# A change to a kernel

A Trainium2 kernel in raw Bass. Each change is traced through the code before it is run; then its result is given, and at the end why.

## The inputs

From the reference program:

~~~python
D_MODEL = 1024
BATCH = 1
SEQ = 1024
DEPTH = 1
MIX_WIDTH = D_MODEL
PLE_DIM = 256
DA_WIDTH = MIX_WIDTH // 2
DA_HEADS = 4
DA_V_DIM = DA_WIDTH // DA_HEADS
DA_HEAD_DIM = DA_V_DIM // 2
ROT_DIM = DA_HEAD_DIM // 4
ROPE_THETA = 500000.0
Q_BLOCK = 128
HG_WIDTH = MIX_WIDTH - DA_WIDTH
HG_HEADS = 4
HG_KEY_DIM = HG_WIDTH // HG_HEADS
HG_VAL_DIM = HG_WIDTH // HG_HEADS
CHUNK = 64
D_FF = 2816
CONV_WIDTH = 3
EPS = 1e-6
IN_SPLIT_SIZES = (
    DA_HEADS * 2 * DA_HEAD_DIM,
    DA_HEADS * 2 * DA_HEAD_DIM,
    DA_HEADS * DA_V_DIM,
    HG_HEADS * HG_KEY_DIM,
    HG_HEADS * HG_KEY_DIM,
    HG_HEADS * HG_KEY_DIM,
    HG_HEADS * HG_VAL_DIM,
    HG_HEADS * HG_VAL_DIM,
)
IN_COLS = sum(IN_SPLIT_SIZES)
IN_SPLIT_POINTS = tuple(int(c) for c in np.cumsum(IN_SPLIT_SIZES)[:-1])
HEAD_DIM = 64
CONV_HEADS = 4
ATTN_HEADS = 8
SGU_HEADS = 4
CONV_W = CONV_HEADS * HEAD_DIM
ATTN_W = ATTN_HEADS * HEAD_DIM
SGU_W = SGU_HEADS * HEAD_DIM
D_MIX = CONV_W + ATTN_W + SGU_W
def setup_inputs(seed=0):
    out = dict(first_inputs(seed))
    for name, value in second_inputs(seed + 1).items():
        if name != "x":
            out[name + "_2"] = value
    return out
def setup_inputs(seed=0):
    import zlib
    import numpy as np
    out = dict(_drawn_inputs(seed))
    spreads = {}
    factors = {'lam_q1': 64.0,
     'hg_lb_gamma': 3.104,
     'ffn_conv_b': 5.149,
     'norm_ple_g': 6.537,
     'q_norm_g_2': 5.144,
     'k_norm_g_2': 7.132,
     'sgu_norm_g_2': 6.376,
     'sgu_b_2': 4.696,
     'norm3_g_2': 36.358}
    for name, (base, spread) in spreads.items():
        noise = np.random.default_rng([zlib.crc32(name.encode()), seed]).standard_normal(out[name].shape)
        drawn = base * np.exp(spread * noise) if base else spread * noise
        out[name] = jnp.asarray(drawn.astype(out[name].dtype))
    for name, factor in factors.items():
        out[name] = (out[name] * factor).astype(out[name].dtype)
    return out
~~~

## The kernel

This version passes the check below. Parts that the changes do not touch are left out, as marked.

~~~python
from contextlib import ExitStack
import numpy as np
import concourse.bass as bass
from concourse import mybir
F32 = mybir.dt.float32
F32R = mybir.dt.float32r
I32 = mybir.dt.int32
ALU = mybir.AluOpType
ACT = mybir.ActivationFunctionType
AX_X = mybir.AxisListType.X
P = 128
T = 1024
HALF = 512
KT = 8
# ... lines 15 to 20 left out
HEADS = 4
# ... lines 22 to 24 left out
LAMBDA_INIT = 0.2
# ... lines 26 to 35 left out
NVEC = _at
DER = {}
# ... lines 38 to 40 left out
    DER[_name] = _at
    _at += _n
NDER = _at
U_DA = 0
U_HG = U_DA + 3 * HEADS
# ... lines 46 to 87 left out
Q_MIX, Q_FFN, Q_PLE, Q_1, Q_2, Q_3 = range(0, 6 * KT, KT)
# ... lines 89 to 91 left out
def half_no(u, hf):
    return 2 * u + hf + 1
SEGS = [seg for j in range(KT) for seg in
        ([(j, HALF * (j // 4), P * (j % 4 + 1), True)] + ([(j, 0, HALF, False)] if j >= 4 else []))]
NSEG = len(SEGS)
def filling(u0, n, slots, nk=KT, first=0, end=None):
    steps = [(u, hf, k) for u in range(u0, u0 + n) for hf in range(2) for k in range(nk)][first:end]
    return [steps[i * len(steps) // slots:(i + 1) * len(steps) // slots] for i in range(slots)]
# ... lines 100 to 106 stand in the diff
    parts = filling(*hg_fill(h), 2 * LEVELS + 4 + 3)
    slots = []
    for i in range(2 * LEVELS + 4):
        n = 2 if i in (1, 7, 13) else 1
# ... lines 111 to 121 left out
def bass_two_blocks(nc, io):
    ctx = ExitStack()
    with ctx:
# ... lines 125 to 127 left out
        def sem(name):
            return ctx.enter_context(nc.semaphore(name))
        KB = 1024
        a_hi = at("a_hi", (KT, T), 0, F32R)
        a_lo = at("a_lo", (KT, T), 32 * KB, F32R)
# ... lines 133 to 136 left out
        w_raw = at("w_raw", (2, T), 160 * KB)
        w_hi = at("w_hi", (2, T), 168 * KB, F32R)
        w_lo = at("w_lo", (2, T), 176 * KB, F32R)
        rstd = at("rstd", T, 184 * KB)
        TMP = 188 * KB
        pad_a = at("pad_a", (2, 1032), TMP)
        sq = at("sq", (2, 1032), TMP)
        c_buf = at("c_buf", T, TMP + 8256)
        ss = at("ss", T, TMP + 8256 + 4096)
        CST = TMP + 8256 + 8192
        ident = at("ident", P, CST)
        cst = at("cst", 8, CST + 512)
        vec = at("vec", NVEC, CST + 544)
        VEC_END = CST + 544 + (4 * NVEC + 31) // 32 * 32
        der = at("der", NDER, VEC_END)
# ... lines 152 to 156 left out
        one = cst[:, 0:1]
        blk2 = cst[:, 1:3]
        invf = cst[:, 4:5]
# ... lines 160 to 163 left out
        dq = [at("dq_even", (2, T), S0), at("dq_odd", (2, T), 144 * KB)]
# ... lines 165 to 169 left out
        dqz = [at("dqz0", T, S0 + 28 * KB, F32R), at("dqz1", T, S0 + 36 * KB, F32R)]
        dv = at("dv", T, S0 + 8 * KB)
# ... lines 172 to 176 left out
        sinm = at("sinm", T, S0 + 44 * KB)
        swapm = at("swapm", P, S0 + 48 * KB)
        ang = at("ang", T, S0 + 49 * KB)
        ang2 = at("ang2", 64, S0 + 53 * KB)
        posi = at("posi", 64, S0 + 57 * KB, mybir.dt.int32)
        turn_ = [at("turn_sin", 64, S0 + 58 * KB), at("turn_cos", 64, S0 + 58 * KB + 256),
                 at("turn_neg", 64, S0 + 58 * KB + 512)]
        hq = [at("hq_even", T, S0), at("hq_odd", T, TMP)]
        hz = [[at("hzf_even", T, S0 + 4 * KB), at("hzb_even", T, S0 + 8 * KB)],
# ... lines 186 to 230 left out
        fss = at("fss", (2, T), S0 + 48 * KB)
        ps = ctx.enter_context(nc.psum_tensor("ps", [P, 8, HALF], F32))
        def banks(a, n=2):
# ... lines 234 to 239 stand in the diff
        w_split = sem("w_split")
        acc_full = sem("acc_full")
        acc_free = sem("acc_free")
# ... lines 243 to 245 left out
        h_hi = sem("h_hi")
        h_lo = sem("h_lo")
        sq_ready = sem("sq_ready")
        ss_ready = sem("ss_ready")
        st_sum = sem("st_sum")
        st_var = sem("st_var")
# ... lines 252 to 260 left out
        pos_in = sem("pos_in")
        ang_ready = sem("ang_ready")
        cs_ready = sem("cs_ready")
# ... lines 264 to 267 left out
        z_clear = sem("z_clear")
        z_in = sem("z_in")
        swap_dma = sem("swap_dma")
        der_ready = sem("der_ready")
        lam_mm = sem("lam_mm")
        lam_exp = sem("lam_exp")
        swapped = sem("swapped")
        qk_ready = sem("qk_ready")
        v_tr = sem("v_tr")
        v_ready = sem("v_ready")
        scored = sem("scored")
# ... lines 279 to 328 left out
        lam_ready = sem("lam_ready")
        g_ready = sem("g_ready")
# ... lines 331 to 339 left out
        qk_low = sem("qk_low")
        e_mm = sem("e_mm")
        e_out = sem("e_out")
# ... lines 343 to 356 stand in the diff
                sp_.dma_start(rope[order].rearrange("f (b t) -> (f b) t", t=64), turn_[order][:, :]
                              ).then_inc(cs_out, 16)
            sp_.wait_ge(cs_clear, 2)
            sp_.wait_ge(cs_out, 48)
            for n, m, r in ((2, sinm, 0), (0, sinm, 8), (2, sinm, 64), (0, sinm, 72), (1, cosm, 0),
                            (1, cosm, 8), (1, cosm, 64), (1, cosm, 72)):
                sp_.dma_start(m[r:r + 8, :], rope[n]).then_inc(cs_in, 16)
            def swap_rows(h, i):
                t = 1 - i
                sp_.wait_ge(acc_free, half_no(U_DA + 3 * h + i, 1))
                if i:
# ... lines 368 to 398 stand in the diff
                    sp_.wait_ge(w_split, u - 1)
                    sp_.dma_start(w_raw[:, s, 0:cols[s]],
                                  src[bass.ds(2 * i + s, 1), :, 0:cols[s]].rearrange("u p n -> (u p) n")
                                  ).then_inc(w_in[s], 16)
# ... lines 403 to 409 stand in the diff
                sp_.wait_ge(w_split, u - 1)
                sp_.dma_start(w_raw[:, u % 2, 0:HALF], io["w_out"][k]).then_inc(w_in[u % 2], 16)
                if k == 1:
                    sp_.wait_ge(acc_full, half_no(U_OUT - 1, 1))
                    for j in range(KT):
                        sp_.dma_start(xpart[j][:, :], io["x"][:, j, :]).then_inc(x_in[j], 16)
            for gi, n in enumerate(GROUPS1):
                weights(f"w_gu{gi}", U_GU[gi], 2 * n)
                if gi == len(GROUPS1) - 1:
                    sp_.wait_ge(acc_full, half_no(U_DN[-2] + KT - 1, 1))
                    sp_.dma_start(p_raw[:, :, :], io["p"]).then_inc(p_in, 16)
# ... lines 421 to 424 left out
            for gi, n in enumerate(GROUPS2):
                weights(f"w_f1{gi}", U_F1[gi], n)
                if gi == len(GROUPS2) - 1:
                    sp_.wait_ge(acc_full, half_no(U_F2[-2] + KT - 1, 1))
                    sp_.dma_start(p_raw[:, :, :], io["p2"]).then_inc(p_in, 16)
                weights(f"w_f2{gi}", U_F2[gi], KT, (n * P, n * P))
            weights("w_ple2", U_PLE2, NE + KT)
            sp_.wait_ge(out_done, 16 * KT)
        @block.gpsimd
        def _(pool):
            pool.memset(der[:, DER["zero"]:DER["zero"] + 1], 0.0).then_inc(der_ready, 1)
            pool.wait_ge(der_ready, 1)
            zero = der[:, DER["zero"]:DER["zero"] + 1]
            pool.memset(sinm[:, :], 0.0).then_inc(cs_clear, 1)
            pool.memset(cosm[:, :], 1.0).then_inc(cs_clear, 1)
            for m in range(2):
                pool.memset(dqz[m][:, :].bitcast(F32), 0.0).then_inc(z_clear, 1)
            def split(u0, n, cols=(T, T)):
                def one_unit(u, s, turn, first):
                    if not first:
                        pool.wait_ge(w_in[s], 16 * (turn + 1))
                        pool.wait_ge(acc_full, half_no(u - 2, 1))
                        nc.gpsimd.tensor_tensor(w_hi[:, s, 0:cols[s]], w_raw[:, s, 0:cols[s]],
                                                zero.to_broadcast([P, cols[s]]), ALU.add).then_inc(w_hi_done, 1)
                    pool.wait_ge(w_hi_done, u + 1)
                    nc.gpsimd.tensor_tensor(w_lo[:, s, 0:cols[s]], w_raw[:, s, 0:cols[s]],
                                            w_hi[:, s, 0:cols[s]].bitcast(F32), ALU.subtract).then_inc(w_split, 1)
# ... lines 452 to 472 left out
        def _(pe):
            mm = nc.tensor.matmul
            def k_step(u, hf, k, s, hi, lo, nk, bank=None, free=None):
                bank = hf if bank is None else bank
                if k == 0 and hf == 0:
                    pe.wait_ge(w_split, u + 1)
                if k == 0 and free is not None:
                    pe.wait_ge(acc_free, free)
                elif k == 0 and bank == hf and not (isinstance(u, int) and half_no(u, hf) <= 2):
                    pe.wait_ge(acc_free, half_no(u, hf) - 2)
                cols = slice(hf * HALF, hf * HALF + HALF)
                wh, wl = w_hi[:, s, k * P:(k + 1) * P], w_lo[:, s, k * P:(k + 1) * P]
                mm(ps[:, bank, :], wh, hi[:, k, cols], start=(k == 0), stop=False)
                mm(ps[:, bank, :], wh, lo[:, k, cols], start=False, stop=False)
                last = mm(ps[:, bank, :], wl, hi[:, k, cols], start=False, stop=(k == nk - 1))
                if k == nk - 1:
                    last.then_inc(acc_full, 1)
                return last
            def gemm_half(u, hf, s, hi, lo, nk, wait_k=None, first=0, end=None):
                for k in range(first, nk if end is None else end):
                    if wait_k:
                        wait_k(k)
                    k_step(u, hf, k, s, hi, lo, nk)
# ... lines 496 to 507 left out
            def gated_half(u, hf, k):
                if k == 0 and hf == 0:
                    pe.wait_ge(w_split, u + 1)
                if k == 0:
                    pe.wait_ge(acc_free, half_no(u, hf) - 2)
# ... lines 513 to 519 left out
            def gemm(u, s, hi, lo, nk, wait_k=None):
                gemm_half(u, 0, s, hi, lo, nk, wait_k)
# ... lines 522 to 556 left out
            def transposes(src, bank, done):
                for c in range(KT):
                    last = nc.tensor.transpose(ps[:, bank + c // 4, (c % 4) * P:(c % 4 + 1) * P],
                                               src[:, c * P:(c + 1) * P], ident[:, :])
                last.then_inc(done, 1)
            def normed_units(n, q0, u0, ss_count):
                for k in range(KT - 1):
                    pe.wait_ge(h_lo, q0 + k + 1)
                    k_step(u0, 0, k, 0, a_hi, a_lo, KT, 2)
                for k in range(KT - 1):
                    if k == 3:
                        pe.wait_ge(ss_ready, ss_count)
                        st_sums(ss, one, 1)
                    k_step(u0, 1, k, 0, a_hi, a_lo, KT, 3)
                pe.wait_ge(h_lo, q0 + KT)
                for hf in range(2):
                    k_step(u0, hf, KT - 1, 0, a_hi, a_lo, KT, 2 + hf)
                st_bcast(n, 1, 5)
# ... lines 575 to 592 stand in the diff
            for k in range(2, KT):
                k_step(2, 0, k, 0, a_hi, a_lo, KT, 4)
            def scores(h, qt, m):
                g = KT * h + qt
                t = slice(qt * P, (qt + 1) * P)
                if g:
                    pe.wait_ge(exp_done, 2 * (g - 1) + m + 1)
                for hf in range(2):
                    mm(ps[:, 2 + 2 * m + hf, :], dqs[h % 2][m][:, t], dkk[h % 2][m][:, hf * HALF:(hf + 1) * HALF],
                       start=True, stop=False)
                for hf in range(2):
                    last = mm(ps[:, 2 + 2 * m + hf, :], dqz[m][:, t], dkl[h % 2][:, hf * HALF:(hf + 1) * HALF],
                              start=False, stop=True)
                last.then_inc(scored, 1)
            def turn_weights(h, qt, r):
# ... lines 608 to 611 left out
                for c in range(4):
                    last = nc.tensor.transpose(ps[:, 6, c * P:(c + 1) * P],
                                               de0[:, g % 2, (4 * r + c) * P:(4 * r + c + 1) * P],
                                               ident[:, :])
                last.then_inc(w_tr, 1)
            def weigh(h, qt):
# ... lines 618 to 620 left out
                for c in range(KT):
                    if c % 4 == 0:
                        pe.wait_ge(wt_ready, 2 * g + c // 4 + 1)
                    last = mm(ps[:, 7, (qt % 4) * P:(qt % 4 + 1) * P], dvt[:, c, :],
                              dwt[:, c // 4, (c % 4) * P:(c % 4 + 1) * P], start=(c == 0),
                              stop=(c == KT - 1))
                last.then_inc(o_mm, 1)
            def values_turned(h):
# ... lines 629 to 644 stand in the diff
                pe.wait_ge(qk_low, 2 * h + 2)
                pe.wait_ge(z_in, 32 * (h + 1))
                if h == 0:
                    pe.wait_ge(qk_ready, 2)
                for qt in range(KT):
                    scores(h, qt, 0)
                    fill(slots[3 * qt])
                    if qt == 0:
# ... lines 653 to 657 left out
                        if h:
                            pe.wait_ge(o_sq, h)
                            st_sums(ang, one, 1)
# ... lines 661 to 678 left out
            for h in range(HEADS):
                u = U_HG + 5 * h
                slots = hg_slots(h) if h + 1 < HEADS else out_fill()
                add = fill if h + 1 < HEADS else fill_out
# ... lines 683 to 687 left out
                pe.wait_ge(acc_free, half_no(u + 3, 1))
# ... lines 689 to 730 left out
                if h + 1 == HEADS:
                    pe.wait_ge(acc_free, half_no(U_OUT + 5, 1))
# ... lines 733 to 965 left out
        def _(dve):
            tt = nc.vector.tensor_tensor
            ts = nc.vector.tensor_scalar
            stt = nc.vector.scalar_tensor_tensor
            steps = [0]
            def step(ins):
                ins.then_inc(dve_step, 1)
                steps[0] += 1
                dve.wait_ge(dve_step, steps[0])
            def col(name, j=0, n=1):
                return vec[:, bass.ds(VEC[name] + j, n)]
            def dcol(name, j=0, n=1):
                return der[:, bass.ds(DER[name] + j, n)]
            def leave(u, dst, first=0, bank=0):
                for hf in range(2):
                    dve.wait_ge(acc_full, half_no(u, hf))
                    tt(dst[:, first + hf * HALF:first + (hf + 1) * HALF], ps[:, bank + hf, :],
                       rstd[:, hf * HALF:(hf + 1) * HALF], ALU.mult).then_inc(acc_free, 1)
            def leave_half(u, hf, dst, bank=None):
                dve.wait_ge(acc_full, half_no(u, hf))
                tt(dst[:, hf * HALF:(hf + 1) * HALF], ps[:, hf if bank is None else bank, :], rstd[:, hf * HALF:(hf + 1) * HALF],
                   ALU.mult).then_inc(acc_free, 1)
# ... lines 988 to 990 left out
            def prep(q, k, gain, xk):
                dve.wait_ge(h_hi, q + k + 1)
                stt(a_lo[:, k, :], xk, gain, a_hi[:, k, :].bitcast(F32), ALU.mult,
                    ALU.subtract).then_inc(h_lo, 1)
                dve.wait_ge(sq_ready, q + k + 1)
                if q + k:
                    dve.wait_ge(ss_ready, q + k)
                tt(ss[:, :], ss[:, :], sq[:, k % 2, 0:T], ALU.add).then_inc(ss_ready, 1)
            def st_inverse(n, ncols, scale):
                dve.wait_ge(st_sum, n + 1)
                ts(sm[:, 1, 0:ncols], ps[:, 7, 0:ncols], scale, EPS, ALU.mult, ALU.add).then_inc(st_var, 1)
                dve.wait_ge(st_root, n + 1)
                nc.vector.reciprocal(sm[:, 3, 0:ncols], sm[:, 2, 0:ncols]).then_inc(st_inv, 1)
            def da_inverse(h):
                n = N_DA + h
                s1 = dsum[:, h % 2, 0, :]
                step(stt(deps[:, :], s1, EPS, s1, ALU.mult, ALU.mult))
                dve.wait_ge(st_sum, n + 1)
                stt(sm[:, 1, 0:8], ps[:, 7, 0:8], 1.0 / P, deps[:, :], ALU.mult, ALU.add).then_inc(st_var, 1)
            def da_root(h):
# ... lines 1011 to 1025 stand in the diff
                step(ts(w, w, MAGIC, None, ALU.add))
                step(ts(w, w, MAGIC, None, ALU.subtract))
                step(stt(dst, w, -TURN[0], a, ALU.mult, ALU.add))
                for part in TURN[1:]:
# ... lines 1030 to 1053 stand in the diff
                stt(a_lo[:, k, :], x[:, k, :], col("norm_mix", k), a_hi[:, k, :].bitcast(F32), ALU.mult,
# ... lines 1055 to 1068 stand in the diff
                step(nc.vector.reduce_max(rows[:, m, 0:1], banks(2 + 2 * m), AX_X))
                if g:
                    dve.wait_ge(exp_done, 2 * (g - 1) + m + 1)
                ts(rows[:, m, 1:2], rows[:, m, 0:1], -0.125, None, ALU.mult).then_inc(max_ready, 1)
            def combine(h, qt):
# ... lines 1074 to 1076 left out
                step(nc.vector.reciprocal(rows[:, r, 5:6], dsum[:, h % 2, 1, qt:qt + 1]))
                step(stt(rows[:, r, 6:7], rows[:, r, 5:6], dcol("neg_lam"), dsum[:, h % 2, 0, qt:qt + 1],
                         ALU.mult, ALU.mult))
                stt(de0[:, r, :], de1[:, :], rows[:, r, 6:7], de0[:, r, :], ALU.mult,
                    ALU.add).then_inc(w_ready, 1)
# ... lines 1082 to 1088 stand in the diff
            def rotate(h, t, part):
                qk, other = dq[h % 2][0:80, t, :], ang[0:80, :]
                if part == 0:
                    dve.wait_ge(swap_dma, 64 * (2 * (h - 1) + 2 - t))
                    step(tt(other, other, sinm[0:80, :], ALU.mult))
                elif part == 1:
                    step(tt(qk, qk, cosm[0:80, :], ALU.mult))
                else:
                    tt(qk, qk, other, ALU.add).then_inc(qk_ready, 1)
                    dve.wait_ge(qk_ready, 2 * h + 2 - t)
            def low(h, t, m):
                dve.wait_ge(qk_high, 4 * h + 2 * (1 - t) + m + 1)
                r, o = slice(64 * m, 64 * m + 64), slice(64 * (1 - m), 64 * (1 - m) + 64)
                hi = (dkk if t else dqs)[h % 2][m][r, :].bitcast(F32)
                ins = tt(dkl[h % 2][r, :] if t else dqs[h % 2][m][o, :], dq[h % 2][r, t, :], hi, ALU.subtract)
                if m:
                    ins.then_inc(qk_low, 1)
            def da_norm(h, bank):
                dve.wait_ge(st_bc, N_DA + h + 1)
                stt(mix[:, h, :], mix[:, h, :], dcol("subln"), banks(bank), ALU.mult,
# ... lines 1109 to 1125 stand in the diff
                    if qt == 1 and h:
                        da_root(h - 1)
                    row_max(h, qt, 0)
                    if qt == 1 and h:
                        da_norm(h - 1, 6)
                    row_max(h, qt, 1)
                    if qt == 0 and h:
                        da_inverse(h - 1)
# ... lines 1134 to 1155 stand in the diff
            def hg_norm(h, bank):
                dve.wait_ge(st_bc, N_HG + h + 1)
                step(stt(mix[:, HEADS + h, :], mix[:, HEADS + h, :], col("hgn"), banks(bank), ALU.mult,
# ... lines 1159 to 1161 left out
            def mix_low(k, lo, hi):
                dve.wait_ge(f_hi, F_MIX + k + 1)
                tt(lo, mix[:, k, :], hi.bitcast(F32), ALU.subtract).then_inc(f_lo, 1)
            def add_part(slot):
                for u, hf in finished(slot, HEADS):
                    k, c = u - U_OUT, slice(hf * HALF, (hf + 1) * HALF)
                    dve.wait_ge(acc_full, half_no(u, hf))
                    dve.wait_ge(x_in[k], 32)
                    tt(xpart[k][:, c], ps[:, out_bank(k, hf), :], xpart[k][:, c], ALU.add).then_inc(acc_free, 1)
            for h in range(HEADS):
                u = U_HG + 5 * h
                hqh, hzh = hq[h % 2], hz[h % 2]
                o = (h + 1) % 2
                next_ = [hq[o][:, :], hz[o][0][:, :], hz[o][1][:, :]]
# ... lines 1176 to 1198 left out
                tt(hatt[:, :], hk[:, 0, :], hk[:, 1, :], ALU.add).then_inc(ksum_ready, 1)
# ... lines 1200 to 1455 left out
            for p in range(HEADS):
# ... lines 1457 to 1467 left out
                if p + 1 < HEADS:
                    next_ = [sk[(p + 1) % 2][:, 0, :], sk[(p + 1) % 2][:, 1, :]]
                else:
                    next_ = [cc[:, j, :] for j in range(3)]
# ... lines 1472 to 1479 left out
            def short_conv(j):
                dve.wait_ge(acc_free, half_no((U_CV1 if j else U_CV) + 2, 1))
# ... lines 1482 to 1487 left out
            def gate_bias(j):
                dve.wait_ge(gs_mm, j + 1)
                for hh in range(2):
                    r = slice(64 * hh, 64 * hh + 64)
                    tt(chunks(mix[r, 6 + j, :], P), banks(4 + 2 * hh)[r, :].rearrange("p (n t) -> p n t", t=P),
                       gb[r, j, :].rearrange("p (o t) -> p o t", o=1).to_broadcast([64, KT, P]),
                       ALU.add).then_inc(g_done, 1)
# ... lines 1495 to 1507 left out
            tt(gw[:, :, :], gw[:, :, :], gmask[:, :].rearrange("p (o t) -> p o t", o=1)
               .to_broadcast([P, 4, P]), ALU.mult).then_inc(gw_ready, 1)
# ... lines 1510 to 1531 left out
            dve.wait_ge(ss_ready, Q_2 + KT)
            dve.wait_ge(rstd_ready, 5)
            def hidden2(u, s, f, fi):
# ... lines 1535 to 1539 left out
                dve.wait_ge(acc_free, half_no(u, 1))
                stt(pad_a[:, s, 0:T], c_buf[:, :], 0.0, c_buf[:, :], ALU.max, ALU.mult).then_inc(fx_ready, 1)
# ... lines 1542 to 1558 left out
        def _(act):
            def av(out, in_, f, **kw):
                return nc.scalar.activation(out, in_, f, **kw)
            steps = [0]
            def step(ins):
                ins.then_inc(act_step, 1)
                steps[0] += 1
# ... lines 1566 to 1572 stand in the diff
                return der[:, DER[name] + j:DER[name] + j + n]
            def prep(q, k, gain, xk):
                av(a_hi[:, k, :], xk, ACT.Copy, scale=gain).then_inc(h_hi, 1)
                if q + k >= 2:
                    act.wait_ge(ss_ready, q + k - 1)
                av(sq[:, k % 2, 0:T], xk, ACT.Square).then_inc(sq_ready, 1)
            def st_sqrt(n, ncols):
                act.wait_ge(st_var, n + 1)
                av(sm[:, 2, 0:ncols], sm[:, 1, 0:ncols], ACT.Sqrt).then_inc(st_root, 1)
# ... lines 1582 to 1609 stand in the diff
                if m == 0 and g >= 2:
                    act.wait_ge(w_tr, 2 * (g - 1))
                if m == 1 and g:
                    act.wait_ge(w_ready, g)
                av(de1[:, :] if m else de0[:, g % 2, :], banks(2 + 2 * m), ACT.Exp, scale=0.125,
                   bias=rows[:, m, 1:2], accum_out=dsum[:, h % 2, m, qt:qt + 1]).then_inc(exp_done, 1)
            def turned(h, qt, r):
# ... lines 1617 to 1620 left out
                av(dwt[:, r, :], ps[:, 6, :], ACT.Copy).then_inc(wt_ready, 1)
                if r == 1 and qt == 3:
                    output_half(h, 0)
            def output_half(h, hf):
                act.wait_ge(o_mm, KT * h + 4 * hf + 4)
                av(mix[:, h, hf * HALF:(hf + 1) * HALF], ps[:, 7, :], ACT.Copy).then_inc(o_out, 1)
            def high_q(h, m):
                act.wait_ge(qk_ready, 2 * h + 2)
                r = slice(64 * m, 64 * m + 64)
                av(dqs[h % 2][m][r, :], dq[h % 2][r, 0, :], ACT.Copy).then_inc(qk_high, 1)
            def high_k(h, m):
                act.wait_ge(qk_ready, 2 * h + 1)
                r, o = slice(64 * m, 64 * m + 64), slice(64 * (1 - m), 64 * (1 - m) + 64)
                av(dkk[h % 2][m][o, :], dq[h % 2][r, 1, :], ACT.Copy)
                av(dkk[h % 2][m][r, :], dq[h % 2][r, 1, :], ACT.Copy).then_inc(qk_high, 1)
            def value_rows(h):
                act.wait_ge(v_tr, h + 1)
                if h:
                    act.wait_ge(o_mm, KT * h)
                av(dvt[:, :, :], banks(4).rearrange("p (c e) -> p c e", c=KT), ACT.Copy).then_inc(v_ready, 1)
            for m in range(2):
# ... lines 1642 to 1647 stand in the diff
                    for m in range(2):
                        exps(h, qt, m)
                        if qt:
# ... lines 1651 to 1664 stand in the diff
                if h:
                    act.wait_ge(st_sum, N_DA + h)
                av(ang[:, :], mix[:, h, :], ACT.Square).then_inc(o_sq, 1)
            act.dma_start(hmask[:, :, :], io["hmask"]).then_inc(hmask_in, 16)
            def mix_high(k, hi):
                act.wait_ge(mix_ready, k + 1)
                act.wait_ge(acc_full, half_no(U_OUT - 1, 1))
                av(hi, mix[:, k, :], ACT.Copy).then_inc(f_hi, 1)
            for h in range(HEADS):
                u = U_HG + 5 * h
                hzh = hz[h % 2]
                for d in range(2):
                    act.wait_ge(acc_free, half_no(u + 1 + d, 1))
                    av(hf_[:, d, :], hzh[d][:, :], ACT.Sigmoid).then_inc(sig_done, 1)
                    av(hk[:, d, :], hzh[d][:, :], ACT.Sigmoid, scale=-1.0).then_inc(sig_done, 1)
                st_sqrt(N_HG + h - 1, 8)
                act.wait_ge(v_tr, HEADS + h + 1)
                av(hvt[:, :, :], banks(2).rearrange("p (c e) -> p c e", c=KT), ACT.Copy).then_inc(v_ready, 1)
                for l in range(LEVELS):
                    for g in range(2):
# ... lines 1685 to 1689 left out
                        av(hkd_flat[:, g * HALF:(g + 1) * HALF].rearrange("p (n h t) -> p n h t", h=2, t=hs),
                           halves(hk, l, g * HALF, HALF), ACT.Copy).then_inc(k_joined, 1)
# ... lines 1692 to 1696 left out
                for d in range(2):
# ... lines 1698 to 1700 left out
                    av(hkd[:, :, :], banks(2).rearrange("p (c e) -> p c e", c=KT),
                       ACT.Copy).then_inc(kdt_ready, 1)
                act.wait_ge(acc_free, half_no(u + 4, 1))
                av(hg[:, :], hg[:, :], ACT.Silu).then_inc(silu_done, 1)
                act.wait_ge(ho_mm, h + 1)
                av(mix[:, HEADS + h, :], banks(6), ACT.Copy).then_inc(ho_out, 1)
                act.wait_ge(ho_out, h + 1)
                av(hkd_flat, mix[:, HEADS + h, :], ACT.Square).then_inc(o_sq, 1)
            st_sqrt(N_HG + HEADS - 1, 8)
            def rounded(first, last, m):
                act.wait_ge(mix_ready, m)
                for k in range(first, last):
                    av(b_hi[:, k, :], mix[:, k, :], ACT.Copy).then_inc(f_hi, 1)
# ... lines 1714 to 1717 left out
            def preps(q, u0, gain):
                for k in range(KT):
                    act.wait_ge(acc_free, half_no(u0 + k, 1))
                    prep(q, k, col(gain, k), x[:, k, :])
            def high(f, s, j, first, fx):
                until(fx_ready, fx)
                av(b_hi[:, bass.ds(j, 1), :].rearrange("p a b -> p (a b)"), pad_a[:, s, first:first + T],
                   ACT.Copy).then_inc(f_hi, 1)
            def round_embedding(turn):
                act.wait_ge(p_in, 16 * (turn + 1))
                for k in range(PT):
                    av(b_hi[:, 6 + k, :], p_raw[:, k, :], ACT.Copy).then_inc(p_hi, 1)
# ... lines 1730 to 1744 left out
            def final_high(k):
                if k < KT - 1:
                    act.wait_ge(a_free, k + 1)
                av(a_hi[:, k, :], x[:, k, :], ACT.Copy, scale=dcol("fin_n1", k)).then_inc(h_hi, 1)
# ... lines 1749 to 1893 left out
def constants():
    f = np.float32
    ident = np.eye(P, dtype=f)
    cst = np.zeros((P, 8), f)
# ... lines 1898 to 1918 left out
def kernel(**inputs):
# ... lines 1920 to 1934 left out
    arrays["pos"] = np.tile(v["positions"].reshape(T // 64, 64), (8, 1))
    vecs = {
# ... lines 1937 to 1940 left out
        "qn": cols(np.tile(v["q_norm_g_2"][0], 2), 1), "kn": cols(np.tile(v["k_norm_g_2"][0], 2), 1),
# ... lines 1942 to 1948 left out
    lam = np.zeros((P, 4), v["lam_q1"].dtype)
# ... lines 1950 to 1983 left out
    io = {k: nc.dram_tensor(f"in_{k}", a.shape, mybir.dt.from_np(a.dtype), kind="ExternalInput").ap()
          for k, a in arrays.items()}
    io["out"] = nc.dram_tensor("out_x", (P, KT, T), F32, kind="ExternalOutput").ap()
# ... lines 1987 to 1990 left out
~~~

## The check

Each version is built for the chip and then run in the instruction-level simulator with its race detector on. The run must end, and the outputs must be finite and agree with the reference within bounds. A version can fail by a data race, a semaphore race, a deadlock, NaN or inf, wrong values, a read of memory that it has not written, or a refusal by the build. The simulator fills memory that was never written with NaN and refuses most reads of bytes that still belong to an earlier tile.

## Change 1, to the kernel above

~~~diff
--- before.py
+++ after.py
@@ -100,7 +100,7 @@
 def finished(slot, nk=KT):
     return [(u, hf) for u, hf, k in slot if k == nk - 1]
 def da_fill(h):
-    return (U_DA + 3 * (h + 1), 3) if h + 1 < HEADS else (U_HG, 3)
+    return (U_DA + 3 * h + 4, 3) if h + 1 < HEADS else (U_HG + 1, 2)
 def hg_fill(h):
     return (U_HG + 5 * (h + 1), 3)
 def hg_slots(h):
@@ -234,6 +234,7 @@
             return ps[:, a:a + n, :].rearrange("p a b -> p (a b)")
         x_back = nc.dram_tensor("x_back", (P, KT, T), F32, kind="Internal").ap()
         rope = nc.dram_tensor("rope", (3, 8, T), F32, kind="Internal").ap()
+        vec_in = sem("vec_in")
         param_in = sem("param_in")
         w_in = [sem(f"w_in{s}") for s in range(2)]
         w_hi_done = sem("w_hi_done")
@@ -343,14 +344,15 @@
         block = ctx.enter_context(nc.Block())
         @block.sync
         def _(sp_):
-            sp_.dma_start(vec[:, :], io["vec"]).then_inc(param_in, 16)
-            sp_.dma_start(ident[:, :], io["ident"]).then_inc(param_in, 16)
-            sp_.dma_start(cst[:, :], io["cst"]).then_inc(param_in, 16)
-            sp_.dma_start(posi[:, :], io["pos"]).then_inc(pos_in, 16)
+            sp_.dma_start(vec[:, :], io["vec"]).then_inc(vec_in, 16)
             for k in range(KT):
                 sp_.dma_start(x[:, k, :], io["x"][:, k, :]).then_inc(x_in[k], 16)
                 if k < 2:
                     sp_.dma_start(w_raw[:, k, :], io["w_mix"][k]).then_inc(w_in[k], 16)
+                elif k == 2:
+                    sp_.dma_start(posi[:, :], io["pos"]).then_inc(pos_in, 16)
+                    sp_.dma_start(cst[:, :], io["cst"]).then_inc(param_in, 16)
+                    sp_.dma_start(ident[:, :], io["ident"]).then_inc(param_in, 16)
             sp_.dma_start(swapm[:, :], io["swap"]).then_inc(swap_in, 16)
             for n, order in enumerate((2, 0, 1)):
                 sp_.wait_ge(cs_ready, n + 1)
@@ -368,31 +370,29 @@
                     sp_.wait_ge(qk_ready, 2 * h + 1)
                 elif h > 1:
                     sp_.wait_ge(st_sum, N_DA + h - 1)
+                else:
+                    sp_.wait_ge(qk_ready, 2)
                 for r in (0, 64):
                     sp_.dma_start(ang[r:r + 8, :], dq[h % 2][r + 8:r + 16, t, :]).then_inc(swap_dma, 16)
                     sp_.dma_start(ang[r + 8:r + 16, :], dq[h % 2][r:r + 8, t, :]).then_inc(swap_dma, 16)
             def pad_queries(h):
                 sp_.wait_ge(qk_high, 4 * h + 4)
-                if h:
-                    sp_.wait_ge(scored, 2 * KT * h)
-                else:
-                    sp_.wait_ge(z_clear, 2)
+                sp_.wait_ge(scored, 2 * KT * h)
                 for m in range(2):
                     r = slice(64 * m, 64 * m + 64)
                     sp_.dma_start(dqz[m][r, :].bitcast(F32), dqs[h % 2][m][r, :].bitcast(F32)).then_inc(z_in, 16)
             def load_mix(u):
                 sp_.wait_ge(w_split, u - 1)
                 sp_.dma_start(w_raw[:, u % 2, :], io["w_mix"][u]).then_inc(w_in[u % 2], 16)
-            for u in range(2, 6):
+            for u in range(2, 7):
                 load_mix(u)
-            pad_queries(0)
             for h in range(1, HEADS):
-                load_mix(U_DA + 3 * h + 3)
                 swap_rows(h, 0)
                 load_mix(U_DA + 3 * h + 4)
                 swap_rows(h, 1)
                 load_mix(U_DA + 3 * h + 5)
                 pad_queries(h)
+                load_mix(U_DA + 3 * h + 6)
             def weights(name, u0, n, cols=(T, T), first=0):
                 src = io[name]
                 def load(i, s, u):
@@ -403,7 +403,6 @@
                 with sp_.Fori(first, n // 2, 1) as i:
                     for s in range(2):
                         load(i, s, u0 + 2 * i + s)
-            load_mix(3 * HEADS + 3)
             weights("w_mix", U_DA, U_OUT, first=(3 * HEADS + 4) // 2)
             for k in range(2 * KT):
                 u = U_OUT + k
@@ -575,18 +574,17 @@
                 for hf in range(2):
                     for k in range(KT):
                         k_step(u0 + 1, hf, k, 1, a_hi, a_lo, KT, hf, half_no(u0 + 1, hf) - 4)
-            pe.wait_ge(param_in, 48)
-            pe.wait_ge(lam_ready, 1)
-            mm(ps[:, 7, 0:2], one[0:64, :].to_broadcast([64, P]), der[0:64, DER["lamp"]:DER["lamp"] + 2],
-               start=True, stop=True).then_inc(lam_mm, 1)
-            pe.wait_ge(lam_exp, 1)
             for k in range(KT):
                 pe.wait_ge(h_lo, k + 1)
                 for u in range(2):
                     for hf in range(2):
                         k_step(u, hf, k, u, a_hi, a_lo, KT, 2 * u + hf)
+            pe.wait_ge(param_in, 32)
             pe.wait_ge(ss_ready, KT)
             st_sums(ss, one, 1)
+            pe.wait_ge(lam_ready, 1)
+            mm(ps[:, 7, 32:34], one[0:64, :].to_broadcast([64, P]), der[0:64, DER["lamp"]:DER["lamp"] + 2],
+               start=True, stop=True).then_inc(lam_mm, 1)
             for k in range(2):
                 k_step(2, 0, k, 0, a_hi, a_lo, KT, 4)
             st_bcast(N_MIX, 1, 5)
@@ -629,16 +627,19 @@
                 pe.wait_ge(acc_free, half_no(U_DA + 3 * h + 2, 1))
                 pe.wait_ge(exp_done, 2 * KT * h)
                 transposes(dv, 4, v_tr)
-            gemm_half(U_DA + 2, 1, (U_DA + 2) % 2, a_hi, a_lo, KT)
             pe.wait_ge(swap_in, 16)
             pe.wait_ge(rstd_ready, 1)
-            pe.wait_ge(acc_free, half_no(U_DA + 2, 0))
+            pe.wait_ge(lam_exp, 1)
             for t in (1, 0):
+                pe.wait_ge(acc_free, half_no(U_DA + 1 - t, 1))
                 for hf in range(2):
-                    last = mm(ps[:, 2 + 2 * t + hf, :], swapm[:, :], dq[0][:, t, hf * HALF:(hf + 1) * HALF],
+                    last = mm(ps[:, (2, 6)[t] + hf, :], swapm[:, :], dq[0][:, t, hf * HALF:(hf + 1) * HALF],
                               start=True, stop=True)
                 last.then_inc(swapped, 1)
-            pe.wait_ge(qk_ready, 1)
+            gemm_half(U_DA + 2, 1, (U_DA + 2) % 2, a_hi, a_lo, KT)
+            for hf in range(2):
+                for k in range(KT):
+                    k_step(U_DA + 3, hf, k, 1, a_hi, a_lo, KT, hf, half_no(U_DA + 1 + hf, 1))
             values_turned(0)
             for h in range(HEADS):
                 slots = filling(*da_fill(h), 3 * KT + 3)
@@ -1011,15 +1012,6 @@
                 n = N_DA + h
                 dve.wait_ge(st_root, n + 1)
                 nc.vector.reciprocal(sm[:, 3, 0:8], sm[:, 2, 0:8]).then_inc(st_inv, 1)
-            dve.wait_ge(param_in, 48)
-            step(tt(dcol("fin_n1", 0, 8), col("final", 0, 8), col("norm1", 0, 8), ALU.mult))
-            step(ts(dcol("subln"), col("subln"), 1.0 - LAMBDA_INIT, None, ALU.mult))
-            step(ts(dcol("qn"), col("qn"), 0.125, None, ALU.mult))
-            step(tt(dcol("lamp"), col("lam", 0), col("lam", 1), ALU.mult))
-            tt(dcol("lamp", 1), col("lam", 2), col("lam", 3), ALU.mult).then_inc(lam_ready, 1)
-            step(tt(dcol("lb", 0, 8), col("gamma0", 0, 8), col("gamma1", 0, 8), ALU.max))
-            step(tt(dcol("g0", 0, 8), col("gamma0", 0, 8), dcol("lb", 0, 8), ALU.subtract))
-            tt(dcol("g1", 0, 8), col("gamma1", 0, 8), dcol("lb", 0, 8), ALU.subtract).then_inc(g_ready, 1)
             def table(n, off):
                 a, w, dst = ang[:, 0:64], ang2[:, 0:64], turn_[n][:, :]
                 step(ts(w, a, float(np.float32(1.0 / TWO_PI)), off, ALU.mult, ALU.add))
@@ -1030,24 +1022,35 @@
                     step(stt(dst, w, -part, dst, ALU.mult, ALU.add))
                 step(ts(dst, dst, float(off * TWO_PI), 3.1415925, ALU.add, ALU.min))
                 ts(dst, dst, -3.1415925, None, ALU.max).then_inc(ang_ready, 1)
-            dve.wait_ge(pos_in, 16)
-            step(nc.vector.tensor_copy(ang[:, 0:64], posi[:, :]))
-            step(ts(ang[:, 0:64], ang[:, 0:64], invf, None, ALU.mult))
-            table(0, 0.0)
-            table(1, 0.25)
-            dve.wait_ge(lam_exp, 1)
-            step(tt(dcol("g1", 0, 8), dcol("g0", 0, 8), dcol("g1", 0, 8), ALU.add))
-            step(nc.vector.reciprocal(dcol("g1", 0, 8), dcol("g1", 0, 8)))
-            step(tt(dcol("lb", 0, 8), dcol("g0", 0, 8), dcol("g1", 0, 8), ALU.mult))
-            step(ts(dcol("omlb", 0, 8), dcol("lb", 0, 8), -1.0, 1.0, ALU.mult, ALU.add))
-            step(stt(dcol("neg_lam"), dcol("lame", 1), LAMBDA_INIT, dcol("lame", 0), ALU.subtract,
-                     ALU.subtract))
-            step(nc.vector.memset(ss[:, :], 0.0))
+            def angles():
+                dve.wait_ge(pos_in, 16)
+                dve.wait_ge(param_in, 32)
+                step(nc.vector.tensor_copy(ang[:, 0:64], posi[:, :]))
+                step(ts(ang[:, 0:64], ang[:, 0:64], invf, None, ALU.mult))
+            def products():
+                step(tt(dcol("fin_n1", 0, 8), col("final", 0, 8), col("norm1", 0, 8), ALU.mult))
+                step(ts(dcol("subln"), col("subln"), 1.0 - LAMBDA_INIT, None, ALU.mult))
+                step(ts(dcol("qn"), col("qn"), 0.125, None, ALU.mult))
+                step(tt(dcol("lamp"), col("lam", 0), col("lam", 1), ALU.mult))
+                tt(dcol("lamp", 1), col("lam", 2), col("lam", 3), ALU.mult).then_inc(lam_ready, 1)
+                step(tt(dcol("lb", 0, 8), col("gamma0", 0, 8), col("gamma1", 0, 8), ALU.max))
+                step(tt(dcol("g0", 0, 8), col("gamma0", 0, 8), dcol("lb", 0, 8), ALU.subtract))
+                tt(dcol("g1", 0, 8), col("gamma1", 0, 8), dcol("lb", 0, 8), ALU.subtract).then_inc(g_ready, 1)
+            def bounds():
+                dve.wait_ge(lam_exp, 1)
+                step(tt(dcol("g1", 0, 8), dcol("g0", 0, 8), dcol("g1", 0, 8), ALU.add))
+                step(nc.vector.reciprocal(dcol("g1", 0, 8), dcol("g1", 0, 8)))
+                step(tt(dcol("lb", 0, 8), dcol("g0", 0, 8), dcol("g1", 0, 8), ALU.mult))
+                step(ts(dcol("omlb", 0, 8), dcol("lb", 0, 8), -1.0, 1.0, ALU.mult, ALU.add))
+                step(stt(dcol("neg_lam"), dcol("lame", 1), LAMBDA_INIT, dcol("lame", 0), ALU.subtract,
+                         ALU.subtract))
             def first_sum(k):
                 dve.wait_ge(sq_ready, k + 1)
                 if k:
                     dve.wait_ge(ss_ready, k)
                 tt(ss[:, :], ss[:, :], sq[:, k % 2, 0:T], ALU.add).then_inc(ss_ready, 1)
+            step(nc.vector.memset(ss[:, :], 0.0))
+            dve.wait_ge(vec_in, 16)
             for k in range(KT):
                 dve.wait_ge(x_in[k], 16)
                 dve.wait_ge(h_hi, k + 1)
@@ -1055,14 +1058,19 @@
                     ALU.subtract).then_inc(h_lo, 1)
                 if k:
                     first_sum(k - 1)
+                if k == 3:
+                    angles()
+                    table(0, 0.0)
+                elif k == 4:
+                    table(1, 0.25)
             first_sum(KT - 1)
+            products()
             st_inverse(N_MIX, 8, 1.0 / T)
             dve.wait_ge(rstd_ready, 1)
             leave(U_DA, dq[0][:, 1, :])
             leave(U_DA + 1, dq[0][:, 0, :], 0, 2)
             leave_half(U_DA + 2, 0, dv[:, :], 4)
             dve.wait_ge(cs_in, 128)
-            leave_half(U_DA + 2, 1, dv[:, :])
             def row_max(h, qt, m):
                 g = KT * h + qt
                 dve.wait_ge(scored, 2 * g + m + 1)
@@ -1082,7 +1090,7 @@
             def rotate_first(t):
                 dve.wait_ge(swapped, 2 - t)
                 qk = dq[0][:, t, :]
-                step(tt(ang[:, :], banks(2 + 2 * t), sinm[:, :], ALU.mult))
+                step(tt(ang[:, :], banks((2, 6)[t]), sinm[:, :], ALU.mult))
                 step(tt(qk, qk, cosm[:, :], ALU.mult))
                 tt(qk, qk, ang[:, :], ALU.add).then_inc(qk_ready, 1)
                 dve.wait_ge(qk_ready, 2 - t)
@@ -1109,17 +1117,19 @@
                     ALU.mult).then_inc(mix_ready, 1)
             rotate_first(1)
             rotate_first(0)
+            leave_half(U_DA + 2, 1, dv[:, :])
             for t in (1, 0):
                 for m in range(2):
                     low(0, t, m)
+            leave(U_DA + 3, dq[1][:, 1, :])
+            bounds()
             for h in range(HEADS):
                 u_next = da_fill(h)[0]
                 slots = filling(*da_fill(h), 3 * KT + 3)
                 if h + 1 < HEADS:
-                    o = (h + 1) % 2
-                    next_ = [dq[o][:, 1, :], dq[o][:, 0, :], dv[:, :]]
+                    next_ = [dq[(h + 1) % 2][:, 0, :], dv[:, :], dq[h % 2][:, 1, :] if h + 2 < HEADS else hq[0][:, :]]
                 else:
-                    next_ = [hq[0][:, :], hz[0][0][:, :], hz[0][1][:, :]]
+                    next_ = [hz[0][0][:, :], hz[0][1][:, :]]
                 for qt in range(KT):
                     if qt:
                         combine(h, qt - 1)
@@ -1134,22 +1144,25 @@
                     if qt:
                         evict(sum(slots[3 * qt - 3:3 * qt], []), u_next, next_)
                     if h + 1 < HEADS:
-                        if qt == 4:
-                            for part in range(3):
-                                rotate(h + 1, 1, part)
+                        if qt == 2:
+                            rotate(h + 1, 1, 0)
+                            rotate(h + 1, 1, 1)
+                        elif qt == 3:
+                            rotate(h + 1, 1, 2)
+                        elif qt == 4:
+                            rotate(h + 1, 0, 0)
+                        elif qt == 5:
+                            rotate(h + 1, 0, 1)
+                            low(h + 1, 1, 0)
                         elif qt == 6:
-                            low(h + 1, 1, 0)
+                            rotate(h + 1, 0, 2)
+                            low(h + 1, 1, 1)
                         elif qt == 7:
-                            low(h + 1, 1, 1)
-                            rotate(h + 1, 0, 0)
-                            rotate(h + 1, 0, 1)
+                            low(h + 1, 0, 0)
                 combine(h, KT - 1)
-                if h + 1 < HEADS:
-                    rotate(h + 1, 0, 2)
                 evict(sum(slots[3 * KT - 3:3 * KT], []), u_next, next_)
                 if h + 1 < HEADS:
-                    for m in range(2):
-                        low(h + 1, 0, m)
+                    low(h + 1, 0, 1)
                 evict(sum(slots[3 * KT:], []), u_next, next_)
             def chunks(buf, size):
                 return buf.rearrange("p (n t) -> p n t", t=size)
@@ -1566,7 +1579,7 @@
                 act.wait_ge(act_step, steps[0])
             def until(sem_, value):
                 act.wait_ge(sem_, value)
-                act.wait_ge(param_in, 48)
+                act.wait_ge(param_in, 32)
             def col(name, j=0, n=1):
                 return vec[:, VEC[name] + j:VEC[name] + j + n]
             def dcol(name, j=0, n=1):
@@ -1582,28 +1595,41 @@
             def keep_rstd(bc):
                 act.wait_ge(st_bc, bc)
                 av(rstd[:, :], banks(5), ACT.Copy).then_inc(rstd_ready, 1)
-            act.wait_ge(g_ready, 1)
-            step(av(dcol("g0", 0, 8), dcol("g0", 0, 8), ACT.Exp))
-            step(av(dcol("g1", 0, 8), dcol("g1", 0, 8), ACT.Exp))
-            act.wait_ge(lam_mm, 1)
-            av(dcol("lame", 0, 2), ps[:, 7, 0:2], ACT.Exp).then_inc(lam_exp, 1)
-            act.wait_ge(param_in, 48)
-            for k in range(KT):
+            def gammas():
+                act.wait_ge(g_ready, 1)
+                step(av(dcol("g0", 0, 8), dcol("g0", 0, 8), ACT.Exp))
+                step(av(dcol("g1", 0, 8), dcol("g1", 0, 8), ACT.Exp))
+                act.wait_ge(lam_mm, 1)
+                av(dcol("lame", 0, 2), ps[:, 7, 32:34], ACT.Exp).then_inc(lam_exp, 1)
+            def turns():
+                act.wait_ge(ang_ready, 1)
+                av(turn_[2][:, :], turn_[0][:, :], ACT.Sin, scale=-1.0).then_inc(cs_ready, 1)
+                act.wait_ge(cs_ready, 1)
+                for n in range(2):
+                    act.wait_ge(ang_ready, n + 1)
+                    av(turn_[n][:, :], turn_[n][:, :], ACT.Sin).then_inc(cs_ready, 1)
+            def first_high(k):
                 act.wait_ge(x_in[k], 16)
-                prep(Q_MIX, k, col("norm_mix", k), x[:, k, :])
-                if k < 2:
-                    act.wait_ge(w_in[k], 16)
-                    av(w_hi[:, k, :], w_raw[:, k, :], ACT.Copy).then_inc(w_hi_done, 1)
-                else:
-                    if k == 2:
-                        act.wait_ge(ang_ready, 1)
-                        av(turn_[2][:, :], turn_[0][:, :], ACT.Sin, scale=-1.0).then_inc(cs_ready, 1)
-                        act.wait_ge(cs_ready, 1)
-                        for n in range(2):
-                            act.wait_ge(ang_ready, n + 1)
-                            av(turn_[n][:, :], turn_[n][:, :], ACT.Sin).then_inc(cs_ready, 1)
+                av(a_hi[:, k, :], x[:, k, :], ACT.Copy, scale=col("norm_mix", k)).then_inc(h_hi, 1)
+            def first_square(k):
+                if k >= 2:
+                    act.wait_ge(ss_ready, k - 1)
+                av(sq[:, k % 2, 0:T], x[:, k, :], ACT.Square).then_inc(sq_ready, 1)
+            act.wait_ge(vec_in, 16)
+            for k in range(2):
+                first_high(k)
+                act.wait_ge(w_in[k], 16)
+                av(w_hi[:, k, :], w_raw[:, k, :], ACT.Copy).then_inc(w_hi_done, 1)
+            first_square(0)
+            for k in range(2, KT):
+                first_high(k)
+                first_square(k - 1)
+                if k == 6:
+                    turns()
+            first_square(KT - 1)
             st_sqrt(N_MIX, 8)
             keep_rstd(N_MIX + 1)
+            gammas()
             def exps(h, qt, m):
                 g = KT * h + qt
                 act.wait_ge(max_ready, 2 * g + m + 1)
@@ -1642,6 +1668,10 @@
                 high_k(0, m)
             for m in range(2):
                 high_q(0, m)
+            act.wait_ge(z_clear, 2)
+            for m in range(2):
+                r = slice(64 * m, 64 * m + 64)
+                av(dqz[m][r, :], dq[0][r, 0, :], ACT.Copy).then_inc(z_in, 16)
             for h in range(HEADS):
                 value_rows(h)
                 for qt in range(KT):
@@ -1651,14 +1681,13 @@
                             turned(h, qt - 1, m)
                     if qt == 0 and h:
                         st_sqrt(N_DA + h - 1, 8)
-                    if qt in (5, 6) and h + 1 < HEADS:
-                        high_k(h + 1, qt - 5)
+                    if qt in (4, 5) and h + 1 < HEADS:
+                        high_k(h + 1, qt - 4)
+                    elif qt in (6, 7) and h + 1 < HEADS:
+                        high_q(h + 1, qt - 6)
                 turned(h, KT - 1, 0)
-                if h + 1 < HEADS:
-                    high_q(h + 1, 0)
                 turned(h, KT - 1, 1)
                 if h + 1 < HEADS:
-                    high_q(h + 1, 1)
                     act.wait_ge(qk_ready, 2 * h + 4)
                 output_half(h, 1)
                 act.wait_ge(o_out, 2 * h + 2)
~~~

### Trace

1. Hunks in order.
- `da_fill`: head h fills units 3h+4..3h+6; the last head fills U_HG+1 = 13 and 14.
- New semaphore `vec_in`; `param_in` now counts `cst` and `ident` only (32); `posi`, `cst`, `ident` load after x[2].
- SP: `swap_rows(1, 0)` gains `qk_ready` >= 2; `pad_queries(0)` is removed; loads 2..6 come first, 3h+6 last in each head; `load_mix(15)` outside the loop is removed.
- PE: the lambda matmul moves after `st_sums`, to `ps[:, 7, 32:34]`; swap matmuls go to banks 6,7 (t=1) and 2,3 (t=0); unit 3 runs ahead in banks 0,1.
- DVE: setup is split into `angles`, `products`, `bounds`; new `leave(U_DA + 3, ...)`; new `next_`; rotate and low are rescheduled.
- ACT: `gammas`, `turns`, `first_high`, `first_square`; new copies into `dqz` with `.then_inc(z_in, 16)`; `high_k` at qt 4,5 and `high_q` at qt 6,7.

2. Weight loads. SP loads 2..6, then 7,8,9, 10,11,12 and 13,14,15. `weights` starts at i = 8, unit 16. Each unit is loaded once. `load_mix(6)` needs `w_split` >= 5, so split 4 needs `acc_full` >= half_no(2,1) = 6, which PE gives before head 0. Load 7 needs split 5, which needs `acc_full` >= 8 from unit 3, also before head 0.

3. `acc_full` and `acc_free` order. PE finishes unit 0 (1,2), unit 1 (3,4), unit 2 half 0 (5), half 1 (6) and unit 3 (7,8). DVE frees in the same order: two `leave` calls (4), `leave_half` (5), `leave_half(U_DA + 2, 1)` (6), `leave(U_DA + 3)` (7,8).
- Unit 2 half 1, bank 1, waits for 6−2 = 4.
- Unit 3 half 0, bank 0, waits for half_no(1,1) = 4; bank 0 was freed at 1.
- Unit 3 half 1, bank 1, waits for 6, the read of bank 1.
- Unit 4 waits for 7 and 8.
The swap for t=1 waits for 2 (`dq[0][:, 1]` written); t=0 waits for 4 (banks 2,3 read, `dq[0][:, 0]` written). The numbers agree.

4. Bank 7. The lambda matmul has `start=True`. The Trainium skill, "PSUM — Partial Sum Buffer", states that this clears written-bits over the bank but not data, and that two engines on one bank and quadrant collide even in different columns. Can DVE's `st_inverse` read of `ps[:, 7, 0:8]` overlap the PE write at 32:34? PE waits for `lam_ready`, raised in the middle of `products()`. DVE then runs three more instructions and `st_inverse`, which waits only for `st_sum` >= 1, raised before the lambda matmul in PE's order. No wait orders the DVE read against the PE write. The bytes are disjoint (0:8 against 32:34), but the bank and partitions are the same: `one[0:64, :].to_broadcast([64, P])` gives 128 output partitions. This is an unordered pair on one bank. The body of `st_sums` is left out, so the point of its increment is not visible; the call stands before the lambda matmul.

5. The other users of bank 7. ACT's read at 32:34 in `gammas` follows `keep_rstd`, which waits for `st_bc`, behind `st_inv`, so the DVE read is over. The swap into banks 6,7 waits for `rstd_ready` >= 1 (ACT's read of banks 5,6 finished) and `lam_exp` >= 1. Later writes to banks 6 and 7 follow `qk_ready` >= 2, which comes after `rotate_first(1)` has read them.

6. `values_turned(0)` lost `pe.wait_ge(qk_ready, 1)`. Banks 4,5 no longer hold swap results. Their last readers are the `leave_half` at free 5 and `keep_rstd`; `acc_free` >= 6 and `rstd_ready` cover both.

7. `z_in`. ACT adds 16 twice, giving 32, and PE waits for 32 at h=0. A compute instruction increments by 16, and later SP DMAs use the same semaphore from 32 upward. The Trainium skill, "DMA: Bandwidth & Descriptors", advises a dedicated semaphore that is 0 at first DMA use. `pad_queries(1)` waits for `scored` >= 16, which lies after PE's wait for 32, so the wait cannot be met by mixed increments. Whether the build accepts this shared use is not decided by the printed lines. The copies read `dq[0][r, 0]` after `high_q` waited for `qk_ready` >= 2, and write after `z_clear` >= 2.

8. `dq` reuse. In head h the third fill unit 3h+6 lands in `dq[h % 2][:, 1]`. Among its readers were `high_k(h)` and `low(h, 1, m)`; `low` waits for `qk_high` and runs earlier on DVE, and its m=1 increment `qk_low` gates PE's head h, whose `acc_full` gates the evict. For h=2 it lands in `hq[0]` at S0, the bytes of `dq[0][:, 0]`, last read by `low(2, 0, m)` and `high_q(2)`, behind `qk_low` >= 6. Head 3's `hz[0]` targets at S0+4K and S0+8K were filled in the same head before. `dv` is overwritten by the evict of unit 3h+5, after `values_turned(h)` in PE order and through `acc_full`.

9. `ang` reuse. `swap_rows(1, 0)` writes `ang` after `acc_free` >= 8 and `qk_ready` >= 2, the last `rotate_first` read. `rotate(h+1, 1, ·)` runs at qt 2,3. For h >= 1 the swap needs `st_sum` >= N_DA+h, raised at qt 0. `swap_rows(h+1, 1)` needs unit 3h+4 evicted: 48 steps over 27 slots put step 15 in slot 8 (steps 14,15), evicted at qt 3, ahead of the wait at qt 4. Load 3h+7 sits before it on SP and needs split 3h+5, which needs `acc_full` of unit 3h+3. ACT's Square into `ang` follows `qk_ready` >= 2h+4.

10. Cross waits. `high_k(h+1)` at ACT qt 4,5 needs the DVE qt 3 add. `low(·,1,0)` at DVE qt 5 needs ACT qt 4; `low(·,1,1)` at qt 6 needs ACT qt 5. `high_q(·,0)` at ACT qt 6 needs DVE's qt 6 `rotate`, which precedes `low(·,0,0)` at qt 7. `combine(h, 6)` at DVE qt 7 needs only exps of qt 6, issued before `high_q`. `qk_high` keeps the order k0, k1, q0, q1. No cycle appears.

11. Start-up. `first_square(k)` waits for `ss_ready` >= k−1, and `first_sum(k−2)` comes at DVE trip k−1, which needs `h_hi` >= k, already issued. `turns` at k=6 needs `ang_ready` 2 from DVE trip 4. `angles` waits for `pos_in` and `param_in`. `vec` readers sit behind `vec_in`. `bounds` waits for `lam_exp` and precedes `combine`.

12. Weighing. Counts, loads and buffer reuse close. Two risks remain. The bank 7 pair of step 4 has no ordering on any schedule and occurs first, before head 0; since the check counts PSUM bank conflicts as races, it is the likeliest failure, although the bytes are disjoint and a detector working by address would let it through. The `z_in` use of step 7 is only a possible objection. The forecast is a data race on bank 7.

Verdict before the run: it fails with a data race (chance of passing: 42 in 100).

### Result

The version failed with a data race.

~~~text
PsumBankConflict: PSUM bank conflict (core 0): DVE READ(ps) and the earlier PE WRITE(ps) both use PSUM bank 7, partitions 0-31, and nothing orders them: the earlier instruction is PE instruction #105 and engine DVE is only synchronized with PE instructions through #104.
Prior Instruction I-1795 :  PE Matmult wait:S[lam_ready]>=1 out=[dt.float32@ps_set+3616:[[4096, 128], [1, 2]]] in=[dt.float32@der_66_set+43:[[48, 64], [1, 2]], dt.float32@cst_64_set:[[8, 64], [0, 128]]] start_tensor_calc=True stop_tensor_calc=True tile_size=(64, 128) tile_position=(0, 0)  update:S[lam_mm]++1
Current Instruction I-12094 : DVE TensorScalarPtr wait:S[st_sum]>=1 out=[dt.float32@sm_67_set+32:[[128, 128], [1, 8]]] in=[dt.float32@ps_set+3584:[[4096, 128], [1, 8]], 0.0009765625, 0.000001] op0=AluOpType.mult reverse0=False op1=AluOpType.add reverse1=False apply_transpose=False is_tensor_scalar_addr=False is_scalar_tensor_tensor=False is_tensor_tensor_scan=False negate_second_output=False  update:S[st_var]++1
~~~

## Trying a fix

Step 4 found this: PE instruction #105 is the lambda matmul (`lam_ready` >= 1, bank 7), and DVE, knowing PE through #104 by `st_sum` >= 1, is the `st_inverse` read. The read must wait for `lam_mm`; this leaves the PE order intact.

~~~diff
--- before.py
+++ after.py
@@ -1066,4 +1066,5 @@
             first_sum(KT - 1)
             products()
+            dve.wait_ge(lam_mm, 1)
             st_inverse(N_MIX, 8, 1.0 / T)
             dve.wait_ge(rstd_ready, 1)
~~~

The wait puts the DVE read behind the lambda matmul's completion. That matmul needs only `lam_ready`, raised in `products()` before the wait, and earlier sums, so no cycle forms. Its start flag clears bits, not the sums in columns 0:8. The ACT read follows `st_bc`, and the swap follows `lam_exp`. A later fault in buffer reuse or in the shared `z_in` may have been hidden, since the run stopped early; a pass is still more likely. Chance of passing: 72 in 100.

The patched version passed the check.

The pass confirms that `dve.wait_ge(lam_mm, 1)` orders the bank 7 pair without a deadlock; the patched version was not run on a chip. It cures the fault and keeps the new PE order. Issuing that matmul ahead of `st_sums` is another place, which was not run. The forecast's "needs only" is too narrow: `pe.wait_ge(param_in, 32)` also stands ahead of it.

## Why change 1 failed

The rule comes from the Trainium skill, "PSUM — Partial Sum Buffer": two engines on one bank and 32-partition quadrant collide even in disjoint columns. On a chip an overlap raises `PSUM_COLLISION` and the reader mostly gets wrong sums, so the harm is real. Before the change, the lambda matmul ran first and `pe.wait_ge(lam_exp, 1)` stood ahead of `st_sums`, so `st_sum` covered it.

The trace in hindsight. Step 4 decided it: it named the PE write, the DVE read and the missing wait.

Step 4 rested on the left-out `st_sums`; the message confirms that its increment does not cover the lambda matmul. Step 5's "behind `st_inv`" rested on the left-out `st_bcast`, step 9's "raised at qt 0" on a partly printed block, step 2 on the left-out split loop.

The result settles step 12's doubt: for two engines in PSUM the detector works by bank and quadrant, not by address. The second suspicion, `z_in` incremented by 16 from ACT and shared with DMAs, stands unchanged in the patched version, so build and simulator accept it; on a chip, not run.

To carry over. When a matmul is moved in PE's order, list every DVE or ACT access to the quadrants that it writes in its PSUM bank, and check that a semaphore wait, or a chain of them, orders each against the new position; choosing other columns of the same bank and quadrant gives no protection.
